# A change to a kernel

A Trainium2 kernel in Tile for eight cores. Each change is traced through the code before it is run; then its result is given, and at the end why.

## The inputs

From the reference program:

~~~python
D_MODEL = 1024
BATCH = 1
SEQ = 1024
DEPTH = 2
CHUNK = 64
EPS = 1e-6
HEAD_DV = 64
RWKV_WIDTH = D_MODEL // 2
RWKV_HEADS = RWKV_WIDTH // HEAD_DV
RWKV_N = HEAD_DV
RWKV_DECAY_LORA = 64
RWKV_AAA_LORA = 64
RWKV_MV_LORA = 32
RWKV_GATE_LORA = 128
RWKV_GN_EPS = 64e-5
GLA_WIDTH = D_MODEL // 4
GLA_HEADS = GLA_WIDTH // HEAD_DV
GLA_DK = HEAD_DV // 2
GLA_GATE_LORA = 16
GLA_GATE_TAU = 16.0
RET_WIDTH = D_MODEL - RWKV_WIDTH - GLA_WIDTH
RET_HEADS = RET_WIDTH // HEAD_DV
RET_DK = HEAD_DV // 2
ROPE_BASE = 10000.0
MIX_WIDTH = RWKV_WIDTH + GLA_WIDTH + RET_WIDTH
IN_SIZES = (RWKV_WIDTH, RWKV_WIDTH, RWKV_WIDTH,
            GLA_HEADS * GLA_DK, GLA_HEADS * GLA_DK, GLA_WIDTH, GLA_WIDTH,
            RET_HEADS * RET_DK, RET_HEADS * RET_DK, RET_WIDTH, RET_WIDTH)
D_IN = sum(IN_SIZES)
D_FF = -(-8 * D_MODEL // (3 * 256)) * 256
kernel_name = 'hymba_rwkv7_gla_retnet_adaln_trunk'
~~~

The reference program's inputs, by name, type and shape, before any split over the cores:

~~~text
x: bfloat16 [1, 1024, 1024]
c: bfloat16 [1, 1024]
ada_w: bfloat16 [2, 1024, 6144]
ada_b: bfloat16 [2, 6144]
norm1_g: bfloat16 [2, 1024]
norm2_g: bfloat16 [2, 1024]
w_in: bfloat16 [2, 1024, 3072]
w_out: bfloat16 [2, 1024, 1024]
rk_mu_rkv: bfloat16 [2, 3, 512]
rk_mu_x: bfloat16 [2, 3, 1024]
rk_w0: bfloat16 [2, 512]
rk_w1: bfloat16 [2, 1024, 64]
rk_w2: bfloat16 [2, 64, 512]
rk_a0: bfloat16 [2, 512]
rk_a1: bfloat16 [2, 1024, 64]
rk_a2: bfloat16 [2, 64, 512]
rk_g1: bfloat16 [2, 1024, 128]
rk_g2: bfloat16 [2, 128, 512]
rk_k_k: bfloat16 [2, 512]
rk_k_a: bfloat16 [2, 512]
rk_r_k: bfloat16 [2, 8, 64]
rk_ln_g: bfloat16 [2, 512]
rk_ln_b: bfloat16 [2, 512]
rk_mu_v: bfloat16 [1, 1024]
rk_v0: bfloat16 [1, 512]
rk_v1: bfloat16 [1, 1024, 32]
rk_v2: bfloat16 [1, 32, 512]
gla_a1: bfloat16 [2, 1024, 16]
gla_a2: bfloat16 [2, 16, 128]
gla_ab: bfloat16 [2, 128]
gla_ln_g: bfloat16 [2, 64]
ffn_w_gate: bfloat16 [2, 1024, 2816]
ffn_w_up: bfloat16 [2, 1024, 2816]
ffn_w_down: bfloat16 [2, 2816, 1024]
norm_f_g: bfloat16 [1024]
~~~

## The kernel

This version passes the check below. Parts that the changes do not touch are left out, as marked.

~~~python
import ml_dtypes
import numpy as np
import concourse.bass as bass
from concourse import mybir
BF = mybir.dt.bfloat16
F32 = mybir.dt.float32
AF = mybir.ActivationFunctionType
OP = mybir.AluOpType
ALL = [list(range(8))]
D, S, T, L = 1024, 1024, 128, 2
EPS = 1e-6
GN_EPS = 64e-5
C0 = 0.6065306597126334
# ... lines 14 to 18 left out
def _consts():
# ... lines 20 to 46 left out
    lg = np.log1p(-(2.0 ** (-5.0 - np.arange(4, dtype=np.float64))))
# ... lines 48 to 50 left out
    for h in range(4):
        m, n = row, col
        ex = np.where(same64, np.abs(n - m), n - m)
# ... lines 54 to 58 left out
    cf = np.concatenate(dm + [qdec, kdec, g128], axis=1).astype(np.float32)
# ... lines 60 to 66 left out
    sel = np.zeros((8, 128, 16), np.float32)
# ... lines 68 to 72 left out
def kernel(tc, ins, outs):
    nc = tc.nc
    V, A, P, G = nc.vector, nc.scalar, nc.tensor, nc.gpsimd
# ... lines 76 to 81 left out
    pv_id = nc.vector.partition_id()
    import contextlib
    es = contextlib.ExitStack()
    with es:
        cpool = es.enter_context(tc.tile_pool(name="const", bufs=1))
        wring = es.enter_context(tc.tile_pool(name="wring", bufs=11))
        lpool = es.enter_context(tc.tile_pool(name="lora", bufs=1))
        apool = es.enter_context(tc.tile_pool(name="act", bufs=1))
        wk = es.enter_context(tc.tile_pool(name="wk", bufs=2))
        pp = es.enter_context(tc.tile_pool(name="ps", bufs=8, space=bass.MemoryType.PSUM))
# ... lines 92 to 100 stand in the diff
            tag = share.get(name, name)
            b = 2 if tag in ("ob0", "ob1", "sht") else bufs
            return wk.tile(shape, dt, name=name, tag=tag, bufs=b)
        def bc(ap, n):
            return ap.unsqueeze(2).to_broadcast([ap.shape[0], ap.shape[1], n])
        def bm(ap, n):
            return ap.unsqueeze(1).to_broadcast([ap.shape[0], n, ap.shape[1]])
        def v4(ap):
            return ap.rearrange("p (m t) -> p m t", t=128)
        NOSYNC = mybir.DependencyInfo(mybir.DependencyClass.NoSync, mybir.DependencyReason.DATA)
        SETS = {AF.Ln: "natural_log_exp_and_others", AF.Exp: "natural_log_exp_and_others",
                AF.Tanh: "silu_and_others", AF.Silu: "silu_and_others"}
        phase = {"set": None, "load": None, "users": []}
        def act_phase(name):
            ld = A.preload_act_table_set(name)
            for u in phase["users"]:
                tc.add_manual_dep(ld.ins, u.ins.name, NOSYNC, reason="table order")
            phase.update(set=name, load=ld, users=[])
        def act(out, in_, func, **kw):
            assert SETS[func] == phase["set"]
            i = A.activation(out, in_, func, **kw)
            tc.add_manual_dep(i.ins, phase["load"].ins.name, NOSYNC, reason="table order")
            phase["users"].append(i)
            return i
        NLE, SIL = "natural_log_exp_and_others", "silu_and_others"
# ... lines 126 to 137 left out
        cf = cpool.tile([128, cf_np.shape[1]], F32, name="cf")
        def cc(k, a=0, n=None):
            o, w = coff[k]
            return cb[:, o + a:o + a + (n or w)]
# ... lines 142 to 146 left out
        xt = work([128, 1024], BF, "xt", 1)
        xrow = work([1, 1024], BF, "xrow", 1)
        rope = cpool.tile([128, 2, 128], F32, name="rope")
        sel = cpool.tile([128, 16], F32, name="sel")
# ... lines 151 to 180 left out
        def prow(l, name, n=1, a=0):
            i, o, tot = PR[name]
            per = tot // 2 if name not in ("c", "nf", "mu_v", "v0") else 0
            o += per * l + a
            return pv[i][:, o:o + n]
# ... lines 186 to 188 left out
                t = wring.tile([128, 4, 768], BF, name="wr", tag="wr")
# ... lines 190 to 194 left out
            t = wring.tile([128, 8, n], BF, name="wr", tag="wr")
# ... lines 196 to 202 left out
        def load_lora(l):
            c1 = lpool.tile([128, 8, 304], BF, name="lc1")
# ... lines 205 to 207 left out
            g2 = lpool.tile([128, 512], BF, name="g2")
# ... lines 209 to 218 left out
            cm = apool.tile([128, 8, 288], BF, name="lcm", tag="aup")
# ... lines 220 to 236 left out
        mod = [cpool.tile([128, 48], F32, name="mod%d" % l) for l in range(L)]
        modm = [cpool.tile([128, 6], F32, name="modm%d" % l) for l in range(L)]
        def gather(dst, src, pat):
            with tc.collective(replica_groups=ALL, shared_outs=[dst], sems=1) as c:
                inc = c.remote_dma_broadcast_einops(dst, src, remote_sem=c.sems[0], repeat=pat)
                c.wait_inc(c.sems[0], inc, acquire=[dst])
# ... lines 243 to 257 left out
        lcm = lora_mu(0, lw[0])
        epsc = cpool.tile([128, 3], F32, name="epsc")
# ... lines 260 to 263 left out
        xh = cpool.tile([128, 8], F32, name="xh")
        ps = psum(BF)
# ... lines 266 to 270 left out
        ps = psum()
# ... lines 272 to 275 left out
        def square(k):
            sq = sqt[0]
            A.activation(sq[:, k, 1:129], x[:, k, :], AF.Square)
# ... lines 279 to 281 left out
        def rms():
# ... lines 283 to 286 left out
            rs = work([128, 129], F32, "rs", 1)
# ... lines 288 to 294 left out
        def norm_to_h(rs, s, sh):
            h = apool.tile([128, 8, 129], BF, name="h", tag="h")
            for k in range(8):
                t = work([128, 128], F32, "xnt", 3)
                V.scalar_tensor_tensor(t[:], x[:, k, :], s[:, k:k + 1], rs[:, 1:129], OP.mult, OP.mult)
                A.activation(h[:, k, 1:129], t[:], AF.Identity, bias=sh[:, k:k + 1])
            return h
        def halo_h(h, rs, s, sh):
            sq = sqt[0]
            V.tensor_mul(sq[:, :, 0], xh[:], xh[:])
            ps = psum()
            for k in range(8):
                P.matmul(ps[:, 0:1], cc("mean"), sq[:, k, 0:1], start=(k == 0), stop=(k == 7))
            act(rs[:, 0:1], ps[:, 0:1], AF.Ln, bias=epsc[:, 0:1])
            act(rs[:, 0:1], rs[:, 0:1], AF.Exp, scale=-0.5)
            t = work([128, 8], F32, "hh", 1)
            V.scalar_tensor_tensor(t[:], xh[:], rs[:, 0:1], s[:], OP.mult, OP.mult)
            V.tensor_add(t[:], t[:], sh)
            V.tensor_scalar(h[:, :, 0], t[:], sel[:, 8:9], None, OP.mult)
        new_sq()
        for k in range(8):
            square(k)
        vfirst = cpool.tile([128, 4, 128], BF, name="vfirst")
# ... lines 318 to 372 stand in the diff
                    P.matmul(ps[:, m * 128:(m + 1) * 128], w[p0:p1, m * 128:(m + 1) * 128], src[p0:p1, :], start=True, stop=True)
                return ps
            def sigt(ps, b0, name):
                hb = work([128, 4], F32, name + "b", 1)
                V.tensor_scalar(hb[:], b0, 0.5, None, OP.mult)
                t = work([128, 4, 128], F32, name, 1)
# ... lines 379 to 385 stand in the diff
            qi = apool.tile([128, 4, 128], BF, name="qi", tag="qi")
            oret = apool.tile([128, 256], F32, name="oret", tag="oret")
            ogla = apool.tile([128, 256], F32, name="ogla", tag="ogla")
            gq4 = [apool.tile([128, 4, 128], BF, name="gq4%d" % u, tag="gq4%d" % u) for u in range(2)]
            def side():
                psz = psum()
                P.matmul(psz[:, 0:128], vg2[32:48, 0:128], l3[32:48, :], start=True, stop=True, tile_position=(32, 0))
                z = work([128, 128], F32, "z", 1)
                na = work([128, 128], F32, "na", 1)
                A.activation(z[:], psz[:, 0:128], AF.Identity, bias=prow(l, "ab"))
                V.scalar_tensor_tensor(na[:], z[:], -1.0, z[:], OP.mult, OP.min)
                act(na[:], na[:], AF.Exp)
                act(na[:], na[:], AF.Ln, bias=1.0)
                yield
                V.scalar_tensor_tensor(z[:], z[:], 0.0, na[:], OP.min, OP.subtract)
                bcum = work([128, 128], F32, "bcum", 1)
                V.tensor_tensor_scan(bcum[:], cc("scan", 0, 128), z[:], 0.0, OP.mult, OP.add)
# ... lines 403 to 429 left out
                gk = work([128, 2, 128], BF, "gk", 1)
# ... lines 431 to 435 left out
                for u in range(2):
                    G.tensor_mul(gq4[u][:], bm(gq[:, u, :], 4), bc(cc("hm"), 128))
                yield
                vt = []
                for gi, c in enumerate((1792, 2560)):
                    ps = psum()
                    for k in range(8):
                        P.matmul(ps[:, 0:256], h[:, k, 1:129], wcol(c, k, 256), start=(k == 0), stop=(k == 7))
                    t = apool.tile([128, 256], BF, name="vt%d" % gi, tag="vt%d" % gi)
                    A.copy(t[:], ps[:, 0:256])
                    vt.append(t)
                    yield
                psq = psum()
                proj(psq[:, 0:128], 2304)
                proj(psq[:, 128:256], 2432)
# ... lines 451 to 459 stand in the diff
                t2 = work([128, 2, 128], F32, "rt2", 1)
                V.tensor_mul(t1[:], psq[:, 0:256].rearrange("p (a t) -> p a t", a=2), bm(rope[:, 0, :], 2))
                V.tensor_mul(t2[:], psw2[:, 0:256].rearrange("p (a t) -> p a t", a=2), bm(rope[:, 1, :], 2))
                rot = work([128, 2, 128], BF, "rot", 1)
                G.tensor_add(t1[:], t1[:], t2[:])
                A.copy(rot[:], t1[:])
                q4 = work([128, 4, 128], BF, "q4r", 1)
                G.tensor_mul(q4[:], bm(rot[:, 0, :], 4), bc(cc("hm"), 128))
# ... lines 468 to 481 stand in the diff
                A.copy(gkt[:], pst[:, 0:128])
                psk = psum()
# ... lines 484 to 492 stand in the diff
                attr = work([128, 512], BF, "attr", 1)
                V.tensor_mul(attr[:], psr[:], cf[:, 0:512])
                G.tensor_mul(qi[:], q4[:], bm(cf[:, 512:640], 4))
                pst = psum(BF)
                P.transpose(pst[:, 0:128], kd[:], ident)
                kdt = work([128, 128], BF, "kdt", 1)
                A.copy(kdt[:], pst[:, 0:128])
                psk = psum()
# ... lines 501 to 507 stand in the diff
                    po = 64 * (hh % 2)
                    for u in range(2):
                        P.matmul(pso[po:po + 64, (hh // 2) * 128:(hh // 2 + 1) * 128], vt[0][:, 64 * hh:64 * hh + 64],
                                 att[u][:, hh, :], start=(u == 0), stop=(u == 1), tile_position=(0, po))
                A.copy(ogla[:], pso[:, 0:256])
                yield
                pso = psum()
                for hh in range(4):
                    po = 64 * (hh % 2)
                    P.matmul(pso[po:po + 64, (hh // 2) * 128:(hh // 2 + 1) * 128], vt[1][:, 64 * hh:64 * hh + 64],
                             attr[:, hh * 128:(hh + 1) * 128], start=True, stop=True, tile_position=(0, po))
                A.copy(oret[:], pso[:, 0:256])
                yield
            sgen = side()
# ... lines 522 to 597 stand in the diff
            aab_ = apool.tile([128, 2, 4, 128], BF, name="aab", tag="aab")
            aup_ = apool.tile([128, 2, 3, 4, 128], BF, name="aup", tag="aup")
            aab = [aab_[:, g] for g in range(2)]
            aup = [aup_[:, g] for g in range(2)]
            for g in range(2):
                sl = slice(64 * g, 64 * g + 64)
                ps = psum()
# ... lines 605 to 632 stand in the diff
                        for m in range(4):
                            P.matmul(ps[:, m * 128:(m + 1) * 128], (bet if u == 0 else kap_t)[sl, m, :],
                                     ar[sl, m, 0 if u == 2 else 1, :], start=True, stop=True, tile_position=(64 * g, 0))
                        dst = aup[g][:, u]
# ... lines 637 to 643 stand in the diff
                    pv_ = pst[:, 0:512].rearrange("p (h f) -> p h f", f=64)
                    if kind == "a":
# ... lines 646 to 669 stand in the diff
                V.tensor_mul(o1[:], aab[g][:], bm(cc("o1"), 4))
                ps = psum()
                P.matmul(v4(ps[:]), ident, bm(ident, 4), start=True, stop=True, skip_group_check=True)
                for q in range(4):
                    P.matmul(ps[:, q * 128:(q + 1) * 128], o1[:, q, :], ident, start=False, stop=True, skip_group_check=True)
                gt[g] = work([128, 4, 128], BF, "gt%d" % g, 1)
# ... lines 676 to 681 stand in the diff
            for li, b in enumerate((2, 4, 8, 16, 32)):
                mask = par(bm(cc("o%d" % b), 4), b, 1)
                for g in range(2):
                    ps = psum()
# ... lines 686 to 692 stand in the diff
                    for q in range(4):
                        P.matmul(ps[:, q * 64:(q + 1) * 64], tt[g][:, q, :], par(pz_[:], b, 1)[:, q], start=True, stop=True, skip_group_check=True)
                    P.matmul(ps[:, 256:512], ident, par(tt[g][:], b, 0), start=True, stop=True, skip_group_check=True)
                    for q in range(4):
                        P.matmul(ps[:, 256 + q * 64:256 + (q + 1) * 64], pz_[:, q, :], par(tt[g][:], b, 0)[:, q], start=False, stop=True, skip_group_check=True)
# ... lines 698 to 704 stand in the diff
                    P.matmul(ps[0:64, q * 64:(q + 1) * 64], aab[g][64:128, q, 0:64], gt[g][64:128, q, 64:128], start=True, stop=True, tile_position=(64, 0))
                pt = work([64, 256], BF, "pl%d" % g, 1)
                (A.copy if g else V.tensor_copy)(pt[:], ps[0:64, 0:256])
                ps = psum()
                for q in range(4):
                    P.matmul(ps[0:64, q * 64:(q + 1) * 64], tt[g][0:64, q, 0:64], pt[:, q * 64:(q + 1) * 64], start=True, stop=True, tile_position=(0, 0))
                (A.copy if g else V.tensor_copy)(gt[g][0:64, :, 64:128], ps[0:64, 0:256].rearrange("p (q t) -> p q t", q=4))
            for _ in rgen:
                pass
            wu = apool.tile([128, 8, 128], BF, name="wu", tag="wu")
# ... lines 715 to 720 left out
            for _ in sgen:
# ... lines 722 to 724 left out
            wo = [load_cols(ins["w_out"][l], c * 512, 512) for c in range(2)]
            G.tensor_mul(dg[:], bm(cc("id2"), 4), bc(elt[:, 0:4], 64))
# ... lines 727 to 729 left out
            for hh in range(8):
                p0, m = 64 * (hh % 2), hh // 2
                P.matmul(psM[p0:p0 + 64, m * 64:m * 64 + 64], wu[:, hh, 0:64], btok[:, hh, :], start=True, stop=True, tile_position=(0, p0))
                P.matmul(psN[p0:p0 + 64, m * 64:m * 64 + 64], ktok[:, hh, :], vtok[:, hh, :], start=False, stop=False, tile_position=(0, p0), skip_group_check=True)
                P.matmul(psN[p0:p0 + 64, m * 64:m * 64 + 64], btok[:, hh, :], wu[:, hh, 64:128], start=False, stop=True, tile_position=(0, p0), skip_group_check=True)
# ... lines 735 to 741 stand in the diff
            qt = apool.tile([128, 4, 128], BF, name="qt", tag="qt")
            psQ = psum()
            P.matmul(psQ[:].rearrange("p (m t) -> p m t", t=128), ident, ar[:, :, 1, :], start=True, stop=True, skip_group_check=True)
            psY = psum()
            V.memset(psY[:], 0.0)
            for hh in range(8):
                p0, m, g = 64 * (hh % 2), hh // 2, hh % 2
                P.matmul(psQ[p0:p0 + 64, m * 128:(m + 1) * 128], wu[:, hh, 0:64], aup[g][:, 0, m, :], start=False, stop=True, tile_position=(0, p0), skip_group_check=True)
                P.matmul(psY[p0:p0 + 64, m * 128:(m + 1) * 128], vtok[:, hh, :], aup[g][:, 1, m, :], start=False, stop=False, tile_position=(0, p0), skip_group_check=True)
                P.matmul(psY[p0:p0 + 64, m * 128:(m + 1) * 128], wu[:, hh, 64:128], aup[g][:, 0, m, :], start=False, stop=True, tile_position=(0, p0), skip_group_check=True)
            for m in range(4):
# ... lines 753 to 792 stand in the diff
                    po = 64 * (hh % 2)
                    c0 = u * 256 + (hh // 2) * 128
                    P.matmul(pso[po:po + 64, c0:c0 + 128], gs[:, u, :], qq[:, hh, :], start=True, stop=True, tile_position=(0, po))
# ... lines 796 to 811 stand in the diff
            psg = psum()
            P.matmul(psg[:], cc("bmean"), osq[:], start=True, stop=True)
# ... lines 814 to 844 stand in the diff
            for j2 in range(11):
                t = wring.tile([128, 2, 8, 256], BF, name="wr", tag="wr")
                wload(t[:, 0], wg[:, :, j2 * 256:(j2 + 1) * 256])
                wload(t[:, 1], wu_[:, :, j2 * 256:(j2 + 1) * 256])
                ps = psum()
                for q in range(4):
                    gu, jj = q // 2, q % 2
                    for k in range(8):
                        P.matmul(ps[:, q * 128:(q + 1) * 128], t[:, gu, k, jj * 128:(jj + 1) * 128], h2[:, k, 1:129], start=(k == 0), stop=(k == 7))
                sg = work([128, 256], F32, "sg", 2)
                act(sg[:], ps[:, 0:256], AF.Silu)
                V.tensor_mul(ac[:, 2 * j2:2 * j2 + 2, :].rearrange("p j t -> p (j t)"), sg[:], ps[:, 256:512])
            act_phase(NLE)
            wd = ins["ffn_w_down"][l].rearrange("(j p) c -> p j c", p=128)
            psd = [psum(), psum()]
# ... lines 860 to 864 left out
                t = wring.tile([128, 4, 1024], BF, name="wr", tag="wr")
# ... lines 866 to 875 left out
            if l == 0:
                xl = work([128, 8], F32, "xl", 1)
                V.tensor_copy(xl[:], x[:, :, 127])
                xla = work([128, 8, 8], F32, "xla", 1)
# ... lines 880 to 882 left out
                lcm = lora_mu(1, lw[0])
        rs = rms()
# ... lines 885 to 887 left out
        for hf in range(2):
# ... lines 889 to 893 left out
            oall = wring.tile([128, 8, 512], BF, name="oall%d" % hf, tag="wr")
            gather(oall[:], ot[:, hf * 512:(hf + 1) * 512], "R p f -> S p R f")
            nc.sync.dma_start(out=outs[0][0, :, hf * 512:(hf + 1) * 512].rearrange("(r p) f -> p r f", p=128), in_=oall[:])
~~~

## The check

Each version is built for the chip and then run in the instruction-level simulator with its race detector on. The run must end, and the outputs must be finite and agree with the reference within bounds. A version can fail by a data race, a semaphore race, a deadlock, NaN or inf, wrong values, a read of memory that it has not written, or a refusal by the build. The simulator fills memory that was never written with NaN and refuses most reads of bytes that still belong to an earlier tile. Tile gives a tile its slot at its first write; tiles of one tag take their slots in the order in which the code first writes them, while other ready work may be reordered; a deadlock over slots is found when the kernel is built.

## Change 1, to the kernel above

~~~diff
--- before.py
+++ after.py
@@ -92,9 +92,9 @@
         def psum(dt=F32):
             return pp.tile([128, 512 if dt == F32 else 1024], dt, name="ps", tag="ps")
         share = {
-            "xt": "s1", "yr": "s1", "lc": "s1", "vd": "s2", "rn": "s2", "xrow": "s3", "kf": "s4", "bonf": "s4", "rst": "s4",
+            "xt": "s1", "yr": "s1", "lc": "s1", "vd": "s2", "rn": "s2", "xrow": "s3", "kf": "s4", "lg": "tw", "bg": "ta", "tg": "gep", "orb": "qkb", "s0": "rot", "g0": "gem", "gs": "kd", "rst": "s4",
             "dh": "s3", "kks": "s3", "ot": "s3", "obf": "rr",
-            "bon": "s5", "yb": "s5", "attr": "s5", "ysq": "s6", "attg0": "s6", "osq": "s7", "attg1": "s7", "sg": "sht",
+            "bon": "s5", "yb": "s5", "attr": "s1", "ysq": "s6", "attg0": "s6", "osq": "s7", "attg1": "s7", "sg": "sht",
             "rt1": "sht", "rt2": "sht", "pl0": "ob0", "pl1": "ob1", "y0": "kkr", "emr": "tw", "sge": "epr",
         }
         def work(shape, dt, name, bufs=None):
@@ -318,55 +318,84 @@
         for l in range(L):
             if l == 0:
                 act_phase(NLE)
-            pz_ = apool.tile([128, 2, 5, 4, 128], BF, name="pz", tag="exa")
-            for g in range(2):
-                for i in range(5):
-                    G.memset(pz_[:, g, i], 0.0)
-            pz = [[pz_[:, g, i] for i in range(5)] for g in range(2)]
             rs = rms()
             s1 = scales(l, "n1", 1)
             h = norm_to_h(rs, s1, mod[l][:, 0:8])
-            if l == 1:
-                xm = work([128, 8, 8], F32, "xm", 1)
-                V.tensor_mul(xm[:], xla[:], bc(sel[:, 0:8], 8))
-                V.tensor_reduce(xh[:], xm[:].rearrange("p r f -> p f r"), mybir.AxisListType.X, OP.add)
             dg = work([128, 4, 64], F32, "dg", 1)
-            halo_h(h, rs, s1, mod[l][:, 0:8])
-            act_phase(SIL)
             c1, wa2, g2, vg2 = lw
             dh = work([128, 8, 128], BF, "dh", 1)
-            V.tensor_sub(dh[:], h[:, :, 0:128], h[:, :, 1:129])
             def wcol(c, k, n=128):
                 t = win[c // 512]
                 return t[:, k, c % 512:c % 512 + n]
             def proj(ps, c):
                 for k in range(8):
                     P.matmul(ps, wcol(c, k), h[:, k, 1:129], start=(k == 0), stop=(k == 7))
-            def lora1(ps, a, n, shift=True):
+            def kproj():
+                out = []
+                for hf in range(2):
+                    ps = psum()
+                    for m2 in range(2):
+                        for k in range(8):
+                            P.matmul(ps[:, m2 * 129 + 1:m2 * 129 + 129], wcol(512 + (hf * 2 + m2) * 128, k), h[:, k, 1:129], start=(k == 0), stop=(k == 7), skip_group_check=True)
+                    out.append(ps)
+                return out
+            def shifted(i, name, pre=None):
+                mu = prow(l, "mur", 4, 4 * i)
+                om = work([128, 4], F32, name + "om", 1)
+                V.tensor_scalar(om[:], mu, -1.0, 1.0, OP.mult, OP.add)
+                out = work([128, 4, 128], F32, name, 1)
+                for hf in range(2):
+                    ps = pre[hf] if pre else psum()
+                    for m2 in range(2):
+                        m = hf * 2 + m2
+                        w = 1 if pre else 129
+                        for k in range(8):
+                            P.matmul(ps[:, m2 * 129:m2 * 129 + w], wcol(i * 512 + m * 128, k), h[:, k, 0:w], start=(k == 0), stop=(k == 7), skip_group_check=bool(pre))
+                    for m2 in range(2):
+                        m = hf * 2 + m2
+                        t = work([128, 128], F32, "sht", 2)
+                        A.activation(t[:], ps[:, m2 * 129 + 1:m2 * 129 + 129], AF.Copy, scale=om[:, m:m + 1])
+                        V.scalar_tensor_tensor(out[:, m, :], ps[:, m2 * 129:m2 * 129 + 128], mu[:, m:m + 1], t[:], OP.mult, OP.add)
+                return out
+            def lora1(ps, a, n):
                 for k in range(8):
-                    P.matmul(ps, c1[:, k, a:a + n], h[:, k, 1:129], start=(k == 0), stop=(k == 7 and not shift))
-                if shift:
-                    for k in range(8):
-                        P.matmul(ps, lcm[:, k, a:a + n], dh[:, k, :], start=False, stop=(k == 7))
+                    P.matmul(ps, c1[:, k, a:a + n], h[:, k, 1:129], start=(k == 0), stop=(k == 7), skip_group_check=True)
+            def lora1s(ps, a, n):
+                for k in range(8):
+                    P.matmul(ps, lcm[:, k, a:a + n], dh[:, k, :], start=False, stop=(k == 7), skip_group_check=True)
             l1 = work([128, 128], BF, "l1", 1)
             l2 = work([128, 128], BF, "l2", 1)
             l3 = work([128, 128], BF, "l3", 1)
-            psl = psum()
-            lora1(psl[:, 0:128], 0, 128)
-            act(l1[0:64, :], psl[0:64, 0:128], AF.Tanh)
-            V.tensor_copy(l1[64:128, :], psl[64:128, 0:128])
-            psl = psum()
-            lora1(psl[:, 0:128], 128, 128)
+            ps1, ps2, ps3 = psum(), psum(), psum()
+            lora1(ps1[:, 0:128], 0, 128)
+            lora1(ps2[:, 0:128], 128, 128)
+            lora1(ps3[32:48, 0:128], 288, 16)
+            A.copy(l3[32:48, :], ps3[32:48, 0:128])
+            if l == 1:
+                ps3 = psum()
+                lora1(ps3[0:32, 0:128], 256, 32)
+                kps = kproj()
+                xm = work([128, 8, 8], F32, "xm", 1)
+                V.tensor_mul(xm[:], xla[:], bc(sel[:, 0:8], 8))
+                V.tensor_reduce(xh[:], xm[:].rearrange("p r f -> p f r"), mybir.AxisListType.X, OP.add)
+            halo_h(h, rs, s1, mod[l][:, 0:8])
+            act_phase(SIL)
+            V.tensor_sub(dh[:], h[:, :, 0:128], h[:, :, 1:129])
+            lora1s(ps1[:, 0:128], 0, 128)
+            act(l1[0:64, :], ps1[0:64, 0:128], AF.Tanh)
+            V.tensor_copy(l1[64:128, :], ps1[64:128, 0:128])
+            if l == 1:
+                lora1s(ps3[0:32, 0:128], 256, 32)
+                A.copy(l3[0:32, :], ps3[0:32, 0:128])
+            lora1s(ps2[:, 0:128], 128, 128)
             tg = work([128, 128], F32, "tg", 1)
-            act(tg[:], psl[:, 0:128], AF.Tanh, scale=0.5)
+            act(tg[:], ps2[:, 0:128], AF.Tanh, scale=0.5)
             V.tensor_scalar(l2[:], tg[:], 0.5, 0.5, OP.mult, OP.add)
-            psl = psum()
-            lora1(psl[32:48, 0:128], 288, 16, False)
-            A.copy(l3[32:48, :], psl[32:48, 0:128])
-            if l == 1:
-                psl = psum()
-                lora1(psl[0:32, 0:128], 256, 32)
-                A.copy(l3[0:32, :], psl[0:32, 0:128])
+            pz_ = apool.tile([128, 2, 5, 4, 128], BF, name="pz", tag="exa")
+            for g in range(2):
+                for i in range(5):
+                    G.memset(pz_[:, g, i], 0.0)
+            pz = [[pz_[:, g, i] for i in range(5)] for g in range(2)]
             def lora2(w, p0, p1, src):
                 ps = psum()
                 for m in range(4):
@@ -379,7 +408,9 @@
                 for m in range(4):
                     act(t[:, m, :], ps[:, m * 128:(m + 1) * 128], AF.Tanh, scale=0.5, bias=hb[:, m:m + 1])
                 return t
-            ex = apool.tile([128, 642], BF, name="ex", tag="ex")
+            ex = apool.tile([128, 512], BF, name="ex", tag="ex")
+            ex2 = apool.tile([128, 130], BF, name="ex2", tag="ex2")
+            exb = apool.tile([128, 8, 130], BF, name="exb", tag="exb")
             gg = apool.tile([128, 4, 128], BF, name="gg", tag="gg")
             sil = apool.tile([128, 4, 128], BF, name="sil", tag="sil")
             ge = apool.tile([128, 3], F32, name="ge", tag="ge")
@@ -451,9 +482,6 @@
                 qk = work([128, 256], BF, "qkb", 1)
                 A.copy(qk[:], psq[:, 0:256])
                 yield
-                psg = lora2(g2, 0, 128, l2)
-                A.copy(gg[:].rearrange("p m t -> p (m t)"), psg[:])
-                yield
                 psw2 = psum()
                 P.matmul(psw2[:, 0:256], cc("swap"), qk[:], start=True, stop=True)
                 t1 = work([128, 2, 128], F32, "rt1", 1)
@@ -468,14 +496,6 @@
                 kd = work([128, 128], BF, "kd", 1)
                 G.tensor_mul(kd[:], t1[:, 1, :], cf[:, 640:768])
                 yield
-                att = []
-                for u, mk in ((0, "gml"), (1, "gmu")):
-                    psa_ = psum()
-                    P.matmul(psa_[:], gk[:, u, :], gq4[u][:].rearrange("p h t -> p (h t)"), start=True, stop=True)
-                    t = work([128, 4, 128], BF, "attg%d" % u, 1)
-                    V.tensor_mul(t[:], v4(psa_[:]), bm(cc(mk), 4))
-                    att.append(t)
-                yield
                 pst = psum(BF)
                 P.transpose(pst[:, 0:128], gk[:, 0, :], ident)
                 gkt = work([128, 128], BF, "gkt", 1)
@@ -484,9 +504,9 @@
                 P.matmul(psk[:, 0:256], gkt[:], vt[0][:], start=True, stop=True)
                 for hh in range(4):
                     sl = slice(32 * hh, 32 * hh + 32)
-                    A.activation(ex[sl, 512:576], psk[sl, 64 * hh:64 * hh + 64], AF.Copy, scale=ge[sl, 2:3])
-                G.tensor_copy(ex[:, 640:641], ge[:, 1:2])
-                G.memset(ex[:, 641:642], 0.0)
+                    A.activation(ex2[sl, 0:64], psk[sl, 64 * hh:64 * hh + 64], AF.Copy, scale=ge[sl, 2:3])
+                G.tensor_copy(ex2[:, 128:129], ge[:, 1:2])
+                G.memset(ex2[:, 129:130], 0.0)
                 yield
                 psr = psum()
                 P.matmul(psr[:], rot[:, 1, :], q4[:].rearrange("p h t -> p (h t)"), start=True, stop=True)
@@ -501,7 +521,19 @@
                 P.matmul(psk[:, 0:256], kdt[:], vt[1][:], start=True, stop=True)
                 for hh in range(4):
                     sl = slice(32 * hh, 32 * hh + 32)
-                    A.copy(ex[sl, 576:640], psk[sl, 64 * hh:64 * hh + 64])
+                    A.copy(ex2[sl, 64:128], psk[sl, 64 * hh:64 * hh + 64])
+                gather(exb[:], ex2[:], "R p f -> S p R f")
+                yield
+                psg = lora2(g2, 0, 128, l2)
+                A.copy(gg[:].rearrange("p m t -> p (m t)"), psg[:])
+                yield
+                att = []
+                for u, mk in ((0, "gml"), (1, "gmu")):
+                    psa_ = psum()
+                    P.matmul(psa_[:], gk[:, u, :], gq4[u][:].rearrange("p h t -> p (h t)"), start=True, stop=True)
+                    t = work([128, 4, 128], BF, "attg%d" % u, 1)
+                    V.tensor_mul(t[:], v4(psa_[:]), bm(cc(mk), 4))
+                    att.append(t)
                 yield
                 pso = psum()
                 for hh in range(4):
@@ -522,76 +554,59 @@
             def adv(n=1):
                 for _ in range(n):
                     next(sgen, None)
-            def shifted(i, name):
-                mu = prow(l, "mur", 4, 4 * i)
-                om = work([128, 4], F32, name + "om", 1)
-                V.tensor_scalar(om[:], mu, -1.0, 1.0, OP.mult, OP.add)
-                out = work([128, 4, 128], F32, name, 1)
-                for hf in range(2):
-                    ps = psum()
-                    for m2 in range(2):
-                        m = hf * 2 + m2
-                        for k in range(8):
-                            P.matmul(ps[:, m2 * 129:m2 * 129 + 129], wcol(i * 512 + m * 128, k), h[:, k, :], start=(k == 0), stop=(k == 7))
-                    for m2 in range(2):
-                        m = hf * 2 + m2
-                        t = work([128, 128], F32, "sht", 2)
-                        A.activation(t[:], ps[:, m2 * 129 + 1:m2 * 129 + 129], AF.Copy, scale=om[:, m:m + 1])
-                        V.scalar_tensor_tensor(out[:, m, :], ps[:, m2 * 129:m2 * 129 + 128], mu[:, m:m + 1], t[:], OP.mult, OP.add)
-                return out
-            kx = shifted(1, "kx")
             psw = lora2(wa2, 0, 64, l1)
             tw = sigt(psw, prow(l, "rk_w0", 4), "tw")
+            if l == 0:
+                kx = shifted(1, "kx")
+            else:
+                kx = shifted(1, "kx", kps)
             psa = lora2(wa2, 64, 128, l1)
             ta = sigt(psa, prow(l, "rk_a0", 4), "ta")
             if l == 1:
                 psv = lora2(vg2, 0, 32, l3)
                 sv = sigt(psv, prow(l, "v0", 4), "sv")
                 G.tensor_scalar(sv[:], sv[:], 0.5, 0.5, OP.mult, OP.add)
-            act_phase(NLE)
             kkr = work([128, 4, 128], F32, "kkr", 1)
             kkp = prow(l, "rk_k_k", 4)
             kks = work([128, 4, 128], BF, "kks", 1)
             for m in range(4):
                 A.activation(kks[:, m, :], kx[:, m, :], AF.Square, scale=kkp[:, m:m + 1])
+            act_phase(NLE)
             psn = psum()
             P.matmul(psn[:], cc("bsum"), kks[:].rearrange("p m t -> p (m t)"), start=True, stop=True)
+            lc = work([128, 4, 129], F32, "lc", 1)
+            G.memset(lc[:, :, 0], 0.0)
+            for m in range(4):
+                V.tensor_tensor_scan(lc[:, m, 1:129], cc("scan", 0, 128), tw[:, m, :], 0.0, OP.add, OP.add)
+            lb = work([128, 4], F32, "lb", 1)
+            V.tensor_copy(lb[:], lc[:, :, 128])
+            V.tensor_sub(lc[:], lc[:], bc(lb[:], 129))
             rn = work([128, 512], F32, "rn", 1)
             V.tensor_scalar(rn[:], psn[:], 1e-24, None, OP.max)
             act(rn[:], rn[:], AF.Ln, scale=float(2.0 ** 30))
             act(rn[:], rn[:], AF.Exp, scale=-0.5, bias=epsc[:, 2:3])
-            lc = work([128, 4, 129], F32, "lc", 1)
-            G.memset(lc[:, :, 0], 0.0)
-            for m in range(4):
-                V.tensor_tensor_scan(lc[:, m, 1:129], cc("scan", 0, 128), tw[:, m, :], 0.0, OP.add, OP.add)
-            lb = work([128, 8], F32, "lb", 1)
-            V.tensor_scalar(lb[:, 0:4], lc[:, :, 128], 0.5 * C0, None, OP.mult)
-            V.tensor_scalar(lb[:, 4:8], lc[:, :, 128], -0.5 * C0, None, OP.mult)
             epr = work([128, 4, 129], F32, "epr", 1)
             emr = work([128, 4, 128], F32, "emr", 1)
+            act(epr[:], lc[:], AF.Exp, scale=-0.5 * C0)
+            act(emr[:], lc[:, :, 1:129], AF.Exp, scale=0.5 * C0)
+            elt = apool.tile([128, 4], F32, name="elt", tag="elt")
+            act(elt[:], lb[:], AF.Exp, scale=-0.5 * C0)
+            kap = prow(l, "rk_k_a", 4)
+            hk = work([128, 4], F32, "hk", 1)
+            G.tensor_scalar(hk[:], kap, -1.0, 1.0, OP.mult, OP.add)
+            kf = work([128, 4, 128], F32, "kf", 1)
+            G.tensor_scalar(ta[:], ta[:], 0.5, 0.5, OP.mult, OP.add)
             for m in range(4):
-                act(epr[:, m, :], lc[:, m, :], AF.Exp, scale=-0.5 * C0, bias=lb[:, m:m + 1])
-            for m in range(4):
-                act(emr[:, m, :], lc[:, m, 1:129], AF.Exp, scale=0.5 * C0, bias=lb[:, 4 + m:5 + m])
-            elt = apool.tile([128, 4], F32, name="elt", tag="elt")
-            act(elt[:], lb[:, 4:8], AF.Exp)
+                G.tensor_scalar(kf[:, m, :], ta[:, m, :], kap[:, m:m + 1], hk[:, m:m + 1], OP.mult, OP.add)
+            G.tensor_mul(kf[:], kx[:], kf[:])
             rr = shifted(0, "rr")
-            kap = prow(l, "rk_k_a", 4)
-            hk = work([128, 8], F32, "hk", 1)
-            G.tensor_scalar(hk[:, 0:4], kap, 0.5, None, OP.mult)
-            G.tensor_scalar(hk[:, 4:8], kap, -0.5, 1.0, OP.mult, OP.add)
-            kf = work([128, 4, 128], F32, "kf", 1)
-            for m in range(4):
-                A.activation(kf[:, m, :], ta[:, m, :], AF.Identity, scale=hk[:, m:m + 1], bias=hk[:, 4 + m:5 + m])
-            G.tensor_scalar(ta[:], ta[:], 0.5, 0.5, OP.mult, OP.add)
-            G.tensor_mul(ta[:], ta[:], emr[:])
-            V.tensor_mul(kf[:], kx[:], kf[:])
             ar = apool.tile([128, 4, 2, 128], BF, name="ar", tag="ar")
             bet = work([128, 4, 128], BF, "bet", 1)
             kap_t = work([128, 4, 128], BF, "kapt", 1)
             for m in range(4):
                 V.scalar_tensor_tensor(kkr[:, m, :], kx[:, m, :], kkp[:, m:m + 1], rn[:, m * 128:(m + 1) * 128], OP.mult, OP.mult)
             V.tensor_mul(ar[:, :, 0, :], kkr[:], epr[:, :, 0:128])
+            V.tensor_mul(ta[:], ta[:], emr[:])
             V.tensor_mul(bet[:], kkr[:], ta[:])
             V.tensor_mul(kap_t[:], kf[:], emr[:])
             adv(5)
@@ -605,28 +620,12 @@
                 for m in range(4):
                     P.matmul(ps[:, m * 128:(m + 1) * 128], ar[sl, m, 0, :], bet[sl, m, :], start=True, stop=True, tile_position=(64 * g, 0))
                 V.tensor_mul(aab[g][:], v4(ps[:]), bm(cc("m2"), 4))
-            V.tensor_mul(ar[:, :, 1, :], rr[:], epr[:, :, 1:129])
-            vv = shifted(2, "vv")
-            adv(3)
-            if l == 0:
-                G.tensor_copy(vfirst[:], vv[:])
-            else:
-                t = work([128, 4, 128], F32, "vd", 1)
-                G.tensor_sub(t[:], vfirst[:], vv[:])
-                G.tensor_mul(t[:], t[:], sv[:])
-                G.tensor_add(vv[:], vv[:], t[:])
-            vb = work([128, 4, 128], BF, "vb", 1)
-            A.copy(vb[:], vv[:])
             vtok = apool.tile([128, 8, 64], BF, name="vtok", tag="vtok")
             btok = apool.tile([128, 8, 64], BF, name="btok", tag="btok")
             ktok = apool.tile([128, 8, 64], BF, name="ktok", tag="ktok")
             rhs = apool.tile([128, 8, 128], BF, name="rhs", tag="rhs")
             def rest():
-                bon = work([128, 4, 128], BF, "bon", 1)
-                rkp = prow(l, "rk_r_k", 4)
-                G.tensor_mul(rr[:], rr[:], bc(rkp, 128))
-                G.tensor_mul(bon[:], rr[:], kf[:])
-                for u in (2, 0, 1):
+                def pair(u):
                     for g in range(2):
                         sl = slice(64 * g, 64 * g + 64)
                         ps = psum()
@@ -637,7 +636,7 @@
                         A.copy(dst, v4(ps[:]))
                         G.tensor_mul(dst, dst, bm(cc("nu" if u == 2 else "up"), 4))
                         yield
-                for src, kind in ((vb, "v"), (ar, "a"), (bet, "b"), (kap_t, "k")):
+                def tok(src, kind):
                     pst = psum(BF)
                     for m in range(4):
                         P.transpose(pst[:, m * 128:(m + 1) * 128], ar[:, m, 0, :] if kind == "a" else src[:, m, :], ident)
@@ -646,24 +645,36 @@
                         A.activation(rhs[:, :, 0:64], pv_, AF.Copy, scale=-1.0)
                     else:
                         A.copy({"v": vtok, "b": btok, "k": ktok}[kind][:], pv_)
-                    yield
+                yield from pair(2)
+                tok(vb, "v")
+                yield
+                tok(ar, "a")
+                yield
+                tok(bet, "b")
+                yield
+                tok(kap_t, "k")
+                yield
                 psv = psum()
                 for hh in range(8):
                     P.matmul(psv[:, hh * 64:(hh + 1) * 64], aup[hh % 2][:, 2, hh // 2, :], vtok[:, hh, :], start=True, stop=True)
                 A.copy(rhs[:, :, 64:128], psv[:].rearrange("p (h f) -> p h f", f=64))
                 yield
+                yield from pair(0)
+                yield from pair(1)
+                bon = work([128, 4, 128], BF, "bon", 1)
+                G.tensor_mul(rr[:], rr[:], bc(prow(l, "rk_r_k", 4), 128))
+                G.tensor_mul(bon[:], rr[:], kf[:])
                 psb = psum()
                 P.matmul(psb[:], cc("bsum"), bon[:].rearrange("p m t -> p (m t)"), start=True, stop=True)
                 bf = work([128, 4, 128], F32, "vd", 1)
                 V.tensor_mul(bf[:], v4(psb[:]), vv[:])
-                G.tensor_add(bb[:], bf[:], bc(prow(l, "rk_ln_b", 4), 128))
-                yield
-            bb = apool.tile([128, 4, 128], BF, name="bb", tag="bb")
+                yield
+                bfs.append(bf)
+            bfs = []
             rgen = rest()
-            def adv2(n):
-                for _ in range(n):
-                    if next(rgen, 0) == 0:
-                        next(sgen, None)
+            def adv2(plan):
+                for ch in plan:
+                    next(rgen if ch == "r" else sgen, None)
             tt, gt = [None, None], [None, None]
             for g in range(2):
                 o1 = work([128, 4, 128], BF, "ob%d" % g, 2)
@@ -676,6 +687,18 @@
                 A.copy(gt[g][:], v4(ps[:]))
                 tt[g] = work([128, 4, 128], BF, "tt%d" % g, 1)
                 V.tensor_add(tt[g][:], o1[:], bm(ident, 4))
+            V.tensor_mul(ar[:, :, 1, :], rr[:], epr[:, :, 1:129])
+            vv = shifted(2, "vv")
+            if l == 0:
+                G.tensor_copy(vfirst[:], vv[:])
+            else:
+                t = work([128, 4, 128], F32, "vd", 1)
+                G.tensor_sub(t[:], vfirst[:], vv[:])
+                G.tensor_mul(t[:], t[:], sv[:])
+                G.tensor_add(vv[:], vv[:], t[:])
+            vb = work([128, 4, 128], BF, "vb", 1)
+            A.copy(vb[:], vv[:])
+            adv(3)
             def par(ap, b, odd):
                 v = ap.rearrange("p q (c e u) -> p q c e u", e=2, u=b)
                 return v[:, :, :, odd, :]
@@ -686,7 +709,7 @@
                     for q in range(4):
                         P.matmul(ps[:, q * 64:(q + 1) * 64], aab[g][:, q, :], par(gt[g][:], b, 1)[:, q], start=True, stop=True)
                     V.tensor_mul(par(pz[g][li][:], b, 1), ps[:, 0:256].rearrange("p (q c u) -> p q c u", q=4, u=b), mask)
-                adv2(2 if li else 1)
+                adv2(("s", "s", "s", "s", "ss")[li])
                 for g in range(2):
                     pz_ = pz[g][li]
                     ps = psum()
@@ -698,7 +721,7 @@
                     go = par(gt[g][:], b, 1)
                     V.tensor_add(go, ps[:, 0:256].rearrange("p (q c u) -> p q c u", q=4, u=b), go)
                     A.copy(par(tt[g][:], b, 0), ps[:, 256:512].rearrange("p (q c u) -> p q c u", q=4, u=b))
-                adv2(2)
+                adv2(("rr", "rr", "rr", "rrr", "rr")[li])
             for g in range(2):
                 ps = psum()
                 for q in range(4):
@@ -735,7 +758,7 @@
             A.copy(ex[:, 256:512], psN[:, 0:256])
             for m in range(4):
                 V.scalar_tensor_tensor(ex[:, m * 64:m * 64 + 64], psM[:, m * 64:m * 64 + 64], elt[:, m:m + 1], dg[:, m, :], OP.mult, OP.add)
-            exa = apool.tile([128, 8, 642], BF, name="exa", tag="exa")
+            exa = apool.tile([128, 8, 512], BF, name="exa", tag="exa")
             gather(exa[:], ex[:], "R p f -> S p R f")
             if l == 0:
                 ada(1, adaw1)
@@ -753,40 +776,20 @@
                 A.activation(qt[:, m, :], psQ[:, m * 128:(m + 1) * 128], AF.Copy, scale=elt[:, m:m + 1])
             y0 = work([128, 512], F32, "y0", 1)
             A.copy(y0[:], psY[:])
-            sall = apool.tile([128, 8, 256], BF, name="sall", tag="aup")
             gall = apool.tile([128, 8, 128], F32, name="gall", tag="aab")
             exf = work([128, 8, 1], F32, "exf", 1)
-            V.memset(sall[:, 0, :], 0.0)
-            V.tensor_copy(sall[:, 1, :], exa[:, 0, 256:512])
-            G.memset(gall[:, 0, :], 0.0)
-            G.tensor_copy(exf[:], exa[:, :, 640:641])
-            G.tensor_copy(gall[:, 1, :], exa[:, 0, 512:640])
+            V.memset(gall[:, 0, :], 0.0)
+            V.tensor_copy(exf[:], exb[:, :, 128:129])
+            V.tensor_copy(gall[:, 1, :], exb[:, 0, 0:128])
             for j in range(1, 7):
-                ps = psum()
-                for hh in range(8):
-                    p0, m = 64 * (hh % 2), hh // 2
-                    P.matmul(ps[p0:p0 + 64, m * 64:m * 64 + 64], exa[p0:p0 + 64, j, m * 64:m * 64 + 64],
-                             sall[p0:p0 + 64, j, m * 64:m * 64 + 64], start=True, stop=True, tile_position=(p0, p0))
-                V.tensor_add(sall[:, j + 1, :], ps[:, 0:256], exa[:, j, 256:512])
-                V.scalar_tensor_tensor(gall[:, j + 1, 0:64], gall[:, j, 0:64], exf[:, j, :], exa[:, j, 512:576], OP.mult, OP.add)
-                V.scalar_tensor_tensor(gall[:, j + 1, 64:128], gall[:, j, 64:128], cf[:, 768:769], exa[:, j, 576:640], OP.mult, OP.add)
-            s0 = work([128, 256], BF, "s0", 1)
+                V.scalar_tensor_tensor(gall[:, j + 1, 0:64], gall[:, j, 0:64], exf[:, j, :], exb[:, j, 0:64], OP.mult, OP.add)
+                V.scalar_tensor_tensor(gall[:, j + 1, 64:128], gall[:, j, 64:128], cf[:, 768:769], exb[:, j, 64:128], OP.mult, OP.add)
             g0 = work([128, 128], F32, "g0", 1)
             gs = work([128, 2, 64], BF, "gs", 1)
-            V.tensor_copy(s0[:].unsqueeze(1), sall[:, bass.ds(pv_id, 1), :])
             V.tensor_copy(g0[:].unsqueeze(1), gall[:, bass.ds(pv_id, 1), :])
-            psS = psum()
-            for hh in range(8):
-                p0, m = 64 * (hh % 2), hh // 2
-                P.matmul(psS[p0:p0 + 64, m * 128:(m + 1) * 128], s0[p0:p0 + 64, m * 64:m * 64 + 64],
-                         qt[p0:p0 + 64, m, :], start=True, stop=True, tile_position=(p0, p0))
             V.tensor_scalar(gs[:, 0, :], g0[:, 0:64], ge[:, 0:1], None, OP.mult)
             V.tensor_copy(gs[:, 1, :], g0[:, 64:128])
             yf = apool.tile([128, 8, 128], BF, name="yf", tag="rhs")
-            yb = work([128, 512], BF, "yb", 1)
-            V.tensor_add(yb[:], psS[:], y0[:])
-            psc = psum()
-            P.matmul(psc[:], cc("cent"), yb[:], start=True, stop=True)
             pso = psum()
             for u, qq in ((0, gq4[0]), (1, qi)):
                 for hh in range(4):
@@ -796,16 +799,8 @@
             orb = work([128, 256], BF, "orb", 1)
             V.tensor_add(orb[:], oret[:], pso[:, 256:512])
             V.tensor_add(ogla[:], ogla[:], pso[:, 0:256])
-            ysq = work([128, 512], BF, "ysq", 1)
-            A.activation(ysq[:], psc[:], AF.Square)
-            psv = psum()
-            P.matmul(psv[:], cc("bmean"), ysq[:], start=True, stop=True)
             psr = psum()
             P.matmul(psr[:, 0:256], cc("cent"), orb[:], start=True, stop=True)
-            yr = work([128, 4, 128], F32, "yr", 1)
-            yrf = yr[:].rearrange("p m t -> p (m t)")
-            act(yrf, psv[:], AF.Ln, bias=epsc[:, 1:2])
-            act(yrf, yrf, AF.Exp, scale=-0.5)
             osq = work([128, 512], BF, "osq", 1)
             A.activation(osq[:, 0:256], ogla[:], AF.Square)
             A.activation(osq[:, 256:512], psr[:, 0:256], AF.Square)
@@ -814,31 +809,62 @@
             rst = work([128, 512], F32, "rst", 1)
             act(rst[:], psg[:], AF.Ln, bias=epsc[:, 0:1])
             act(rst[:], rst[:], AF.Exp, scale=-0.5)
-            lng = prow(l, "rk_ln_g", 4)
-            V.tensor_mul(yr[:], yr[:], v4(psc[:]))
-            for m in range(4):
-                V.scalar_tensor_tensor(yr[:, m, :], yr[:, m, :], lng[:, m:m + 1], bb[:, m, :], OP.mult, OP.add)
-            V.tensor_mul(yf[:, 0:4, :], yr[:], gg[:])
             V.tensor_mul(rst[:, 0:256], rst[:, 0:256], ogla[:])
             V.scalar_tensor_tensor(yf[:, 4:6, :].rearrange("p m t -> p (m t)"), rst[:, 0:256], prow(l, "glng"), sil[:, 0:2, :].rearrange("p m t -> p (m t)"), OP.mult, OP.mult)
             V.tensor_mul(rst[:, 256:512], rst[:, 256:512], psr[:, 0:256])
             V.tensor_mul(yf[:, 6:8, :].rearrange("p m t -> p (m t)"), rst[:, 256:512], sil[:, 2:4, :].rearrange("p m t -> p (m t)"))
-            psd = [psum(), psum()]
+            lg = work([128, 4, 128], F32, "lg", 1)
+            bg = work([128, 4, 128], F32, "bg", 1)
+            G.tensor_mul(lg[:], gg[:], bc(prow(l, "rk_ln_g", 4), 128))
+            G.tensor_add(bg[:], bfs[0][:], bc(prow(l, "rk_ln_b", 4), 128))
+            G.tensor_mul(bg[:], bg[:], gg[:])
+            sall = apool.tile([128, 8, 256], BF, name="sall", tag="aup")
+            G.memset(sall[:, 0, :], 0.0)
+            V.tensor_copy(sall[:, 1, :], exa[:, 0, 256:512])
+            for j in range(1, 7):
+                ps = psum()
+                for hh in range(8):
+                    p0, m = 64 * (hh % 2), hh // 2
+                    P.matmul(ps[p0:p0 + 64, m * 64:m * 64 + 64], exa[p0:p0 + 64, j, m * 64:m * 64 + 64],
+                             sall[p0:p0 + 64, j, m * 64:m * 64 + 64], start=True, stop=True, tile_position=(p0, p0))
+                V.tensor_add(sall[:, j + 1, :], ps[:, 0:256], exa[:, j, 256:512])
+            s0 = work([128, 256], BF, "s0", 1)
+            V.tensor_copy(s0[:].unsqueeze(1), sall[:, bass.ds(pv_id, 1), :])
+            psS = psum()
+            for hh in range(8):
+                p0, m = 64 * (hh % 2), hh // 2
+                P.matmul(psS[p0:p0 + 64, m * 128:(m + 1) * 128], s0[p0:p0 + 64, m * 64:m * 64 + 64],
+                         qt[p0:p0 + 64, m, :], start=True, stop=True, tile_position=(p0, p0))
+            yb = work([128, 512], BF, "yb", 1)
+            V.tensor_add(yb[:], psS[:], y0[:])
+            psc = psum()
+            P.matmul(psc[:], cc("cent"), yb[:], start=True, stop=True)
+            ysq = work([128, 512], BF, "ysq", 1)
+            A.activation(ysq[:], psc[:], AF.Square)
+            V.tensor_mul(lg[:], lg[:], v4(psc[:]))
+            psv = psum()
+            P.matmul(psv[:], cc("bmean"), ysq[:], start=True, stop=True)
+            yr = work([128, 4, 128], F32, "yr", 1)
+            yrf = yr[:].rearrange("p m t -> p (m t)")
+            act(yrf, psv[:], AF.Ln, bias=epsc[:, 1:2])
+            act(yrf, yrf, AF.Exp, scale=-0.5)
+            for hf in range(2):
+                sl = slice(2 * hf, 2 * hf + 2)
+                V.tensor_mul(yr[:, sl, :], yr[:, sl, :], lg[:, sl, :])
+                V.tensor_add(yf[:, sl, :], yr[:, sl, :], bg[:, sl, :])
             new_sq()
-            for q in range(2):
-                V.memset(psd[q][:], 0.0)
-            for ks in ((0, 1, 2, 3), (4, 5, 6, 7)):
+            pw = [psum() for _ in range(8)]
+            for ks in ((4, 5, 6, 7), (0, 1, 2, 3)):
                 for m in range(8):
                     for k in ks:
-                        P.matmul(psd[m // 4][:, (m % 4) * 128:(m % 4) * 128 + 128], wo[m // 4][:, k, (m % 4) * 128:(m % 4) * 128 + 128], yf[:, k, :],
-                                 start=False, stop=(k == 7), skip_group_check=True)
-            for m in range(8):
-                V.scalar_tensor_tensor(x[:, m, :], psd[m // 4][:, (m % 4) * 128:(m % 4) * 128 + 128], mod[l][:, 16 + m:17 + m], x[:, m, :], OP.mult, OP.add)
-                square(m)
+                        P.matmul(pw[m][:, 0:128], wo[m // 4][:, k, (m % 4) * 128:(m % 4) * 128 + 128], yf[:, k, :], start=(k == 4), stop=(k == 3))
+                    if k == 3:
+                        V.scalar_tensor_tensor(x[:, m, :], pw[m][:, 0:128], mod[l][:, 16 + m:17 + m], x[:, m, :], OP.mult, OP.add)
+                        square(m)
             rs = rms()
             s2 = scales(l, "n2", 4)
+            h2 = norm_to_h(rs, s2, mod[l][:, 24:32])
             act_phase(SIL)
-            h2 = norm_to_h(rs, s2, mod[l][:, 24:32])
             ac = apool.tile([128, 22, 128], BF, name="actt", tag="exa")
             wg = ins["ffn_w_gate"][l].rearrange("(k p) c -> p k c", p=128)
             wu_ = ins["ffn_w_up"][l].rearrange("(k p) c -> p k c", p=128)
~~~

### Trace

1. The diff, hunk by hunk.
 - `share`: `attr` goes to s1; `lg`→tw, `bg`→ta, `tg`→gep, `orb`→qkb, `s0`→rot, `g0`→gem, `gs`→kd; `kf` gets its own tag; `bonf` goes.
 - Layer head: `pz_` (tag exa) is filled later; `kproj`, `shifted(pre)` and `lora1`/`lora1s` split their matmuls around `halo_h`.
 - `ex` shrinks to 512 columns; `ex2` (130) and `exb` (8×130) are new.
 - `side()`: `gg` and `att` move back, and a gather of `ex2` is added.
 - Main chain: `kx` after `tw`; `lc` is centred by `lb`; `kf` is built on GpSimd; `ar[:, :, 1]` and `vv` move behind `aab`/`tt`.
 - `rest()`: reordered; `bfs` replaces `bb`; `adv2` takes a string.
 - Tail: the GLA/retention part comes first, `sall` later; `lg`/`bg` are folded; `pw` is eight PSUM tiles; `h2` comes before `act_phase(SIL)`.

2. Does the split LoRA group survive in PSUM? `lora1(ps1[:, 0:128], 0, 128)` starts at k=0 and sets the bits; `lora1s` adds with `start=False`. The Trainium skill's PSUM page says a start clears bits over the whole bank for the written quadrants, so another start in that bank between them would spoil the sum. `ps1`, `ps2` and the second `ps3` are separate tiles, and `kproj` and `halo_h` call `psum()` for their own. No start falls between. The first `ps3` (rows 32:48) is copied out before the name is rebound.

3. `kproj` packs two groups in a bank: m2=0 writes columns 1..128, m2=1 writes 130..257. Each finishes k=0..7 before the next start. Later `shifted` with `pre` uses `w = 1` and writes columns 0 and 129, start at k=0. Those starts clear bits, not data, and no later matmul adds to columns 1..128 or 130..257. The reads take `m2*129+1 : m2*129+129` and `m2*129 : m2*129+128`: for m2=1 they are 130..257 and 129..256, all written.

4. Who writes column 0 of `h`? `norm_to_h` writes 1:129, `halo_h` writes column 0. `lora1` and `kproj` read only `h[:, k, 1:129]`. `dh` and `shifted` read column 0 and stand after `halo_h`. In layer 1 `xh` is reduced from `xm` just before `halo_h`. `l3[0:32]` is unwritten in layer 0, but `lora2(vg2, 0, 32, l3)` runs only for l == 1.

5. PSUM slots in layer 1: `ps1`, `ps2`, `ps3`, two of `kps`, and one in `halo_h` make six of eight. The LoRA tiles are read before `psw` needs a bank. `kps` is consumed by `shifted(1, "kx", kps)`. No cycle.

6. Activation tables: `halo_h`'s Ln and Exp precede `act_phase(SIL)`; `tg`, `tw`, `ta`, `sv` use Tanh before `act_phase(NLE)`. `kks` now runs its Square under the SIL set without `act`; Square's presence there is a builder matter, and `square(k)` is likewise called outside `act`. `h2`'s Identity is a filler function by the skill's ScalarE page.

7. Arithmetic of the decay. Earlier: epr = exp(−0.5·C0·lc + 0.5·C0·last). Now lc has `lb` = last subtracted, so exp(−0.5·C0·(lc−last)) is equal; `emr` is its inverse with the shift, and `elt` = exp(−0.5·C0·last). Column 0 becomes −last, as the earlier bias gave. For `kf`: ta becomes a = 0.5·t+0.5 first, then a·kap + (1−kap); the earlier 0.5·kap·t + 1 − 0.5·kap is the same number. `ta` is multiplied by `emr` only after `kf` reads it. The two pointer scalars are `kap` and `hk`; the dtype of `pv` is in left-out lines.

8. Tag sharing. tw: `tw` is last read by the scans, `emr` by `kap_t`, `lg` comes after. ta: last read by `bet`, then `bg`. s1: `lc` ends with the `emr` Exp; `attr` is written in `side()`, whose first step is `adv(5)`, after that; `attr` is read by the time `for _ in sgen` ends; `yr` follows. s2: `rn` ends with `kkr`, `t` with `vv`, then `bf` lives until `bg`, with no further user before the next layer. qkb, rot, kd: their side readers finish before the tail tiles.

9. Tag epr carries `sge`, whose writer is left out. The last read of `epr` is now `V.tensor_mul(ar[:, :, 1, :], rr[:], epr[:, :, 1:129])`, which stands after `adv(5)`. Could `sge` wait for a slot that this read frees while the read waits for `sge`? The multiply needs only `rr`, `epr` and `ar`, all produced before the first `adv`; it takes no PSUM slot. Other ready work may go ahead of a waiting first write, so the slot is freed. The old text also had this multiply after `adv(5)`.

10. `rest()` by hand. Yields: `pair(2)` two, four `tok`, `psv`, `pair(0)` two, `pair(1)` two, last one: 12. The plans hold 2+2+2+3+2 = 11 "r", and `for _ in rgen: pass` runs the twelfth and the code after it, so `bfs.append(bf)` executes before `bfs[0]`. `vb`, `vv`, `ar[:, :, 1]` are made before the first `adv2`. `psv` reads `aup[..][:, 2]` and `vtok`, both already made. `rr` is scaled in place only after `ar[:, :, 1]` read it.

11. The new gather. `ex2` columns 0:64 are filled by four activations of 32 partitions, 64:128 by four copies, 128 from `ge`, 129 by memset: all 130 before the send. `exb` is [128, 8, 130], the reads use 0:128 and 128:129. The receive is acquired through `c.wait_inc(c.sems[0], inc, acquire=[dst])`, with its own collective block. Can layer 1's senders overwrite `exb` while layer 0 reads it? `shared_outs=[dst]` hands that to the collective, and `exb` has a tag to itself. All cores issue the gathers in one order, so no crossing wait appears.

12. The tail. `gall` 1 comes from `exb`, j=1..6 fill 2..7. `sall` is memset on GpSimd in SBUF after `aup_` was read by `psQ`/`psY`. Old result (yr·psc·lng + bb)·gg; new yr·(gg·lng·psc) + (bf + ln_b)·gg: equal. `V.tensor_mul(lg[:], lg[:], v4(psc[:]))` has one PSUM input, legal.

13. `pw` takes all eight banks. First trip ks = 4..7: start at k=4, one bank per m; after it k is 7, so no read. Second trip 0..3 stops at k=3 and the reader runs. `psS`, `psc`, `psv` are all read by work that does not need `pw`, so the last banks free. `rms()` takes a bank after `pw` is read. No cycle.

14. Space: +2048 (`kf`) +2080 (`exb`) +260 (`ex2`), −260 (`ex`), −1024 (`bb`), −2304 (`tg`, `orb`, `s0`, `g0`, `gs` shared): about +0.8 KB. The total cannot be formed; growth is small.

15. No fault was followed to a failure. The riskiest new access is the reading of `exb` filled by peers, closed by `c.wait_inc(... acquire=[dst])`; next is the `epr`/`sge` slot, closed in step 9. What remains is in left-out lines and the space limit. The forecast is that the version passes.

Verdict before the run: it passes the check (chance of passing: 80 in 100).

### Result

The version passed the check.

## Why change 1 passed

A near version deadlocked:

~~~text
concourse.bass_interp.DeadlockException: Deadlock detected!
Tile sall_1393 (needed by I-1394, InstMemset from kernel.py::822) is waiting for a slot of tag 'aup' of pool 'act' (bufs=1); all of that tag's slots are held by aup_691.
Tile bon_1176 (needed by I-1178, InstTensorTensor from kernel.py::666) is waiting for a slot of tag 's5' of pool 'wk' (bufs=1); all of that tag's slots are held by attr_963.
[cut]
~~~

From that version to this one:

~~~diff
--- before.py
+++ after.py
@@ -95,5 +95,5 @@
             "xt": "s1", "yr": "s1", "lc": "s1", "vd": "s2", "rn": "s2", "xrow": "s3", "kf": "s4", "lg": "tw", "bg": "ta", "tg": "gep", "orb": "qkb", "s0": "rot", "g0": "gem", "gs": "kd", "rst": "s4",
             "dh": "s3", "kks": "s3", "ot": "s3", "obf": "rr",
-            "bon": "s5", "yb": "s5", "attr": "s5", "ysq": "s6", "attg0": "s6", "osq": "s7", "attg1": "s7", "sg": "sht",
+            "bon": "s5", "yb": "s5", "attr": "s1", "ysq": "s6", "attg0": "s6", "osq": "s7", "attg1": "s7", "sg": "sht",
             "rt1": "sht", "rt2": "sht", "pl0": "ob0", "pl1": "ob1", "y0": "kkr", "emr": "tw", "sge": "epr",
         }
~~~

The easiest place to break was the slot of `attr`. `side()` writes it before `bon` is first written and reads it only in its last step, in the matmul with `vt[1]` that first writes a new `pso`. The failure implies that this last step comes after `rest()` has ended; the yields in lines 403 to 429, which fix the count, are left out. The twelfth advance of `rgen`, in `for _ in rgen: pass`, writes `bon`, which the old text wrote in the first advance, and `for _ in sgen` follows.

The near version put both `attr` and `bon` on s5. Its message says bon_1176 waits for s5, held by attr_963. The likely cycle, in part not named: the last `pso` has its first write after that of `psb` under tag `ps`; the `psb` matmul needs `bon`; `bon` needs the slot of `attr`; the slot needs the matmul into `pso`. The rule is the stated one, that tiles of one tag are first written in code order. The wait of sall_1393 for `aup` looks like a consequence, since the `psQ` and `psY` readers stand behind the same `ps` order.

Here `"attr": "s1"` removes that edge. On s1 the order is `lc`, `attr`, `yr`: the Exp into `emr` last reads `lc` before `adv(5)`, and `yr` is first written after `sgen` is drained. `bon` shares s5 only with `yb`, which is written in the tail.

On a chip. No chip run of this version is shown, and a pass in the simulator leaves that open.

The trace in hindsight. The forecast was right. Step 8 decided it: it follows `lc`, `attr`, `yr` on s1. It did not ask why `attr` had to leave s5, although step 10 counted the twelfth advance that writes `bon`.

Step 1 is false: "`kf` gets its own tag"; the new `share` still has `"kf": "s4"`. Step 14 is false for the same reason: "+2048 (`kf`)" is 0, and "about +0.8 KB" becomes a drop of 1312 bytes per partition before padding, counting also 32 saved on tag exa and 16 each on `lb` and `hk`.

Steps 6 and 9 rested on table contents and the left-out writer of `sge`; step 11 on what `shared_outs` guarantees. The pass shows no fault from these in the simulator.

To carry over. When interleaved generators are reordered, check for each single-slot tag that the earlier tile's last reader does not itself need a slot, here one of tag `ps`, that comes in code order after work waiting on the later tile.
